# A change to a kernel

A Trainium2 kernel in raw Bass. Each change is traced through the code before it is run; then its result is given, and at the end why.

## The inputs

From the reference program:

~~~python
D_MODEL = 1024
BATCH = 1
SEQ = 1024
DEPTH = 2
ML_HEADS = 4
ML_DK = 64
ML_DV = 128
ML_CHUNK = 64
CONV_K = 4
GLA_HEADS = 4
GLA_DK = 64
GLA_DV = 128
GLA_CHUNK = 64
GLA_LOWRANK = 16
GLA_TAU = 16.0
ML_QK_W = ML_HEADS * ML_DK
ML_V_W = ML_HEADS * ML_DV
GLA_QK_W = GLA_HEADS * GLA_DK
GLA_V_W = GLA_HEADS * GLA_DV
AB_SPLITS = (2 * ML_QK_W, ML_V_W, ML_V_W, ML_HEADS, ML_HEADS, GLA_QK_W, GLA_QK_W, GLA_V_W, GLA_V_W, GLA_LOWRANK)
AB_IN = sum(AB_SPLITS)
AB_OUT = ML_V_W + GLA_V_W
SWA_Q_HEADS = 16
SWA_KV_HEADS = 2
SWA_HEAD_DIM = 64
SWA_GROUP = SWA_Q_HEADS // SWA_KV_HEADS
WINDOW = 128
ROT_DIM = SWA_HEAD_DIM // 4
ROPE_THETA = 500000.0
QKV_W = (SWA_Q_HEADS + 2 * SWA_KV_HEADS) * SWA_HEAD_DIM
N_GROUPS = 4
EXPERTS_PER_GROUP = 8
N_EXPERTS = N_GROUPS * EXPERTS_PER_GROUP
TOP_K = 2
D_FF_EXPERT = 512
MOE_BLOCK = 128
EPS = 1e-6
kernel_name = "hybrid_mlstm_gla_swa_hmoe"
F32 = jnp.float32
~~~

The reference program's inputs, by name, type and shape:

~~~text
x: float32 [1, 1024, 1024]
positions: int32 [1, 1024]
mix_norm: float32 [2, 1024]
ffn_norm: float32 [2, 1024]
final_norm: float32 [1024]
ab_w_in: float32 [1, 1024, 3096]
ab_conv_w: float32 [1, 4, 512]
ab_conv_b: float32 [1, 512]
ml_igate_b: float32 [1, 4]
ml_fgate_b: float32 [1, 4]
ml_head_norm: float32 [1, 512]
gla_w_lr_up: float32 [1, 16, 256]
gla_gate_b: float32 [1, 256]
gla_head_norm: float32 [1, 512]
ab_w_out: float32 [1, 1024, 1024]
swa_w_qkv: float32 [1, 1024, 1280]
swa_b_qkv: float32 [1, 1280]
swa_sinks: float32 [1, 16]
swa_w_o: float32 [1, 1024, 1024]
swa_b_o: float32 [1, 1024]
router_group_w: float32 [2, 1024, 4]
router_group_b: float32 [2, 4]
router_expert_w: float32 [2, 1024, 32]
router_expert_b: float32 [2, 32]
expert_w_gate: float32 [2, 32, 1024, 512]
expert_w_up: float32 [2, 32, 1024, 512]
expert_w_down: float32 [2, 32, 512, 1024]
~~~

## The kernel

This version passes the check below. Parts that the changes do not touch are left out, as marked.

~~~python
from contextlib import ExitStack
import concourse.bass as bass
from concourse import mybir
F32 = mybir.dt.float32
F32R = mybir.dt.float32r
I32 = mybir.dt.int32
U32 = mybir.dt.uint32
ALU = mybir.AluOpType
ACT = mybir.ActivationFunctionType
AX = mybir.AxisListType
ds = bass.ds
P = 128
BANK = 512
EPS = 1e-6
NEG = -1e30
ML_HEADS, GLA_HEADS, DK, DV = 4, 4, 64, 128
# ... lines 17 to 20 left out
Q_HEADS, KV_HEADS, HEAD_DIM, WINDOW = 16, 2, 64, 128
ROT = HEAD_DIM // 4
ROPE_THETA = 500000.0
N_GROUPS, PER_GROUP, TOP_K = 4, 8, 2
N_EXPERTS = N_GROUPS * PER_GROUP
def bc(ap, axis, n):
    a = ap.unsqueeze(axis)
    shape = list(a.shape)
    shape[axis] = n
    return a.broadcast_to(shape)
class Memory:
    def __init__(self, nc, ctx, prefix, keeper=None):
        self.nc, self.ctx, self.prefix, self.sems = nc, ctx, prefix, []
        if keeper is None:
            ctx.callback(self.clear)
        else:
            self.sems = keeper.sems
    def clear(self):
        if self.sems:
            self.nc.clear_and_free_semaphores(self.sems)
            self.nc.all_engine_barrier()
    def sb(self, name, shape, dtype=F32):
        return self.ctx.enter_context(self.nc.sbuf_tensor(f"{self.prefix}_{name}", shape, dtype))
    def ps(self, name, shape, dtype=F32):
        return self.ctx.enter_context(self.nc.psum_tensor(f"{self.prefix}_{name}", shape, dtype))
    def sem(self, name):
        self.sems.append(self.nc.alloc_semaphore(f"{self.prefix}_{name}"))
        return self.sems[-1]
# ... lines 49 to 58 left out
        self.hot, self.top = mem.sb("hot", [P, 2, 2, N_EXPERTS]), mem.sb("top", [P, 2, 8])
        self.rows_u, self.rows_y = mem.sb("rows_u", [P, TABLE], I32), mem.sb("rows_y", [P, TABLE], I32)
        self.late, self.levels = mem.sb("late", [P, 2, 8]), mem.sb("levels", [1, 1], I32)
# ... lines 62 to 65 left out
        self.block_hot, self.work = x[:, 256:768].rearrange("p (k l n) -> p k l n", k=2, l=LEVELS), x[:, 256:320].rearrange("p (k n) -> p k n", k=2)
        self.none, self.table = x[:, 0:256], x[:, 256:512]
        self.both = x[:, 768:1024].rearrange("p (t e) -> p t e", t=8)
# ... lines 69 to 97 left out
        last = v.memset(logits[:, 0, 4:36], 0.0)
    else:
        last = v.tensor_tensor(logits[:, t, 4:36], logits[:, t - 1, 4:36], R.both[:, t - 1], ALU.add)
# ... lines 101 to 121 left out
        last = v.tensor_scalar(R.slot_hot[:, k], c["iota"][:], R.slot[:, k:k + 1], None, ALU.is_equal)
# ... lines 123 to 125 left out
        last = mm(entered, R.slot_hot[:, k], R.block_hot[:, k].rearrange("p l n -> p (l n)"), start=(k == 0), stop=(k == 1))
# ... lines 127 to 148 left out
def split_tensor(mem, name, shape):
    return mem.sb(f"{name}_hi", shape, F32R), mem.sb(f"{name}_lo", shape, F32R)
def experts(nc, keeper, c, A, layer, R, logits, weight, u_rows, y_rows, raw, raw_ready, over, after):
    E, UNITS, RAW, SPLIT = N_EXPERTS, 12, len(raw), 4
    last_pair = E // 2 - 1
    by_partition = lambda name: A[name][layer].rearrange("e (p a k) n -> e a p k n", p=P, a=2)
    w_gate, w_up = by_partition("expert_w_gate"), by_partition("expert_w_up")
    w_down = A["expert_w_down"][layer].rearrange("e (a k p) n -> e a p k n", p=P, a=2)
    with ExitStack() as ctx:
        mem = Memory(nc, ctx, f"exp{layer}", keeper)
        two = lambda name, shape, dt=F32: [mem.sb(f"{name}{j}", shape, dt) for j in range(2)]
# ... lines 160 to 175 stand in the diff
            mem.sem(x) for x in ("hi_ready", "unit_done", "x_turned", "x_hi", "x_cols", "silu_done", "hid_ready",
                                 "hid_turned", "hid_hi", "hid_cols", "y_copied", "y_free"))
# ... lines 178 to 182 left out
        done_count = lambda unit: number(unit) + 1 + SPLIT
        def sync(sp):
# ... lines 185 to 192 left out
            def up_then_down(e, pair, u):
                for half in range(2):
                    load((pair, u + half), w_up[e, half])
# ... lines 196 to 201 stand in the diff
                    up_then_down(e, pair, 6 * q + 2)
                    gate_of(e + 1, pair, 6 * q + 6)
            up_then_down(E - 1, last_pair, 2)
            for half in range(2):
                load((last_pair, 6 + half), w_down[E - 1, half])
        def gpsimd(pool):
            pool.sem_inc(y_free, 1)
            def scatter(e):
                pool.wait_ge(y_copied, e + 2)
                pool.indirect_dma_start(y_rows, bass.IndirectOffsetOnAxis(ap=rows_y[:, e:e + 1], axis=0), y[e % 2][:], None,
                                        bounds_check=2047, oob_is_err=False).then_inc(scattered[e % 2], 16)
            def finish(e):
                pool.wait_ge(scattered[e % 2], 16 * (e // 2) + 16 + 16 * (e % 2))
                pool.sem_inc(y_free, 1)
# ... lines 216 to 225 left out
            pool.indirect_dma_start(y_rows, bass.IndirectOffsetOnAxis(ap=rows_y[:, E - 1:E], axis=0), y[1][:], None,
                                    bounds_check=2047, oob_is_err=False).then_inc(scattered[1], 16)
# ... lines 228 to 230 left out
            for e in range(E - 1):
                scatter(e)
                if e == 0:
                    pool.wait_ge(scattered[1], 16)
                    pool.sem_inc(y_free, 1)
                if e + 4 < E:
# ... lines 237 to 242 stand in the diff
            def turn_x(e, j, pair):
                pe.wait_ge(gathered[j], 16 * pair + 16)
                for k in range(8):
                    last = nc.tensor.transpose(x_turned[:, k], x_rows[j][:, k * P:(k + 1) * P], c["ident"][:])
                last.then_inc(x_turned_s, 1)
            def multiply(unit, x_parts, k0, K, outs, first, last_unit):
# ... lines 249 to 252 left out
                for k in range(K):
                    for n, out in enumerate(outs):
                        cols = slice(n * BANK, (n + 1) * BANK)
# ... lines 256 to 258 left out
                last.then_inc(unit_done, 1)
# ... lines 260 to 266 left out
            def down_of(e, unit):
                pair, u = unit
                pe.wait_ge(hid_cols_s, e + 1)
                pe.wait_ge(y_copied, e + 1)
                for half in range(2):
                    multiply((pair, u + half), (hid_hi, hid_lo), 2 * half, 2, [y_out[:, 0:BANK], y_out[:, BANK:]], half == 0, half == 1)
            def turn_hid(e):
                pe.wait_ge(hid_ready, e + 2)
# ... lines 275 to 292 stand in the diff
                    gate_up(e, (pair, 6 * q))
                    turn_x(e + 1, q, pair + 1)
                    down_of(e - 1, (pair, 6 * q + 4))
                    turn_hid(e)
            gate_up(E - 1, (last_pair, 0))
            down_of(E - 2, (last_pair, 4))
            turn_hid(E - 1)
            down_of(E - 1, (last_pair, 6))
        def scalar(act):
            def make_hi(unit):
                act.wait_ge(raw_ready[raw_slot(unit)], loaded_count(unit))
                act.wait_ge(unit_done, number(unit) + 1)
                nc.scalar.activation(split[split_slot(unit)][0][:], raw[raw_slot(unit)][:], ACT.Copy).then_inc(hi_ready, 1)
            def x_high(e):
                act.wait_ge(x_turned_s, e + 1)
                nc.scalar.activation(x_hi[:], x_turned[:], ACT.Copy).then_inc(x_hi_s, 1)
            def silu_of(e, gate_unit):
                act.wait_ge(unit_done, done_count(gate_unit))
                act.wait_ge(hid_ready, e + 1)
                nc.scalar.activation(silu[:], gate_out[:], ACT.Silu).then_inc(silu_done, 1)
            def hid_high(e):
                act.wait_ge(hid_turned_s, e + 2)
                nc.scalar.activation(hid_hi[:], hid_turned[:], ACT.Copy).then_inc(hid_hi_s, 1)
            def copy_y(e, j, down_unit):
                act.wait_ge(unit_done, done_count(down_unit))
                act.wait_ge(y_free, e + 1)
                nc.scalar.activation(y[j][:], y_out[:], ACT.Copy).then_inc(y_copied, 1)
# ... lines 320 to 346 left out
            make_hi((last_pair, 3))
            make_hi((last_pair, 4))
            silu_of(E - 1, (last_pair, 1))
            for u in range(5, 8):
                make_hi((last_pair, u))
# ... lines 352 to 358 stand in the diff
            dve.sem_inc(hid_ready, 1)
            def make_lo(unit):
                dve.wait_ge(hi_ready, number(unit) + 1)
                hi, lo = split[split_slot(unit)]
                nc.vector.tensor_tensor(lo[:], raw[raw_slot(unit)][:], hi[:].bitcast(F32), ALU.subtract).then_inc(lo_ready[split_slot(unit)], 1)
            def x_low(e):
                dve.wait_ge(x_hi_s, e + 1)
                nc.vector.tensor_tensor(x_lo[:], x_turned[:], x_hi[:].bitcast(F32), ALU.subtract).then_inc(x_cols_s, 1)
            def silu_times_up(e, up_unit):
                dve.wait_ge(unit_done, done_count(up_unit))
                dve.wait_ge(silu_done, e + 1)
                dve.wait_ge(hid_turned_s, e + 1)
                nc.vector.tensor_tensor(hid[:], silu[:], up_out[:], ALU.mult).then_inc(hid_ready, 1)
            def hid_low(e):
                dve.wait_ge(hid_hi_s, e + 1)
                nc.vector.tensor_tensor(hid_lo[:], hid_turned[:], hid_hi[:].bitcast(F32), ALU.subtract).then_inc(hid_cols_s, 1)
# ... lines 375 to 381 left out
            v.tensor_tensor(g_shift[:], logits[:, :, 0:4], bc(g_top[:], 2, 4), ALU.subtract).then_inc(shifted, 1)
# ... lines 383 to 393 left out
            v.reciprocal(weight[:, 0], top[:, 0])
            dve.drain()
# ... lines 396 to 418 stand in the diff
                    for ahead in range(4, 7):
                        make_lo((pair, u + ahead))
                    silu_times_up(e, (pair, u + 3))
                    x_low(e + 1)
                    make_lo((pair, u + 7))
                    make_lo((pair, u + 8))
                    hid_low(e)
# ... lines 426 to 440 stand in the diff
            u = {0: 2, 1: 3, 2: 4, 3: 5, 4: 6, 5: 7}[s]
# ... lines 442 to 449 stand in the diff
    w_up = A["expert_w_up"][layer].rearrange("e (p k) n -> e p k n", p=P)
    w_down = A["expert_w_down"][layer].rearrange("e (k p) n -> e p k n", p=P)
    E = N_EXPERTS
    with ExitStack() as ctx:
        mem = Memory(nc, ctx, f"over{layer}", keeper)
# ... lines 455 to 461 left out
        hid_turned, y_out = mem.ps("hid_turned", [P, 4, P]), mem.ps("y_out", [P, 1024])
        names = ("weights", "gathered", "x_turned_", "x_cols_", "multiplied", "silued", "hid_", "hid_turned_", "hid_cols_", "y_made", "y_copied", "scattered", "stored", "ended")
        s = {n: mem.sem(n) for n in names}
        def each_block(engine, body, first=None, last=None):
            count = engine.value_load(R.levels[0:1, 0:1], min_val=0, max_val=LEVELS - 1)
            with engine.If(count > 0):
# ... lines 468 to 475 left out
                engine.wait_ge(s["ended"], 1)
# ... lines 477 to 507 left out
                    last = nc.tensor.transpose(x_turned[:, k], x_rows[:, k * P:(k + 1) * P], c["ident"][:])
# ... lines 509 to 517 left out
                    last = nc.tensor.transpose(hid_turned[:, k], hid[:, k * P:(k + 1) * P], c["ident"][:])
# ... lines 519 to 545 left out
    X = Stage()
    X.sync, X.gpsimd, X.tensor, X.scalar, X.vector = sync, gpsimd, tensor, scalar, vector
# ... lines 548 to 551 left out
        for half in range(2):
# ... lines 553 to 611 left out
    for layer in range(2):
# ... lines 613 to 615 left out
def fill_patterns(nc, c, pool):
# ... lines 617 to 631 left out
    for slot, (pattern, step), op in ((0, up, ALU.is_gt), (1, down, ALU.is_ge)):
        part = c["swa_add"][:, slot]
# ... lines 634 to 644 left out
def layer0(nc, c, A, h, row_loads, const_loads, logits, router, gate_rows, u_rows, R, raw_ring, ring_ready):
    T, SLOTS, RAW, UNITS = 8, 3, 3, 9
    with ExitStack() as ctx:
        mem = Memory(nc, ctx, "l0")
        arena = mem.sb("arena", [P, 4 * (CONV_K - 1 + 1024) + 4096])
        with ExitStack() as under:
            first = Memory(nc, under, "l0s")
# ... lines 652 to 654 left out
        with ExitStack() as under:
            u_hi, u_lo = split_tensor(Memory(nc, under, "l0u"), "u", [P, T, 8, P])
        with ExitStack() as under:
            first = Memory(nc, under, "l0r")
# ... lines 659 to 661 left out
        with ExitStack() as under:
            first = Memory(nc, under, "l0w")
# ... lines 664 to 679 left out
        rows, junk = [gqk[:, j] for j in range(2)], gqk[:, 2]
# ... lines 681 to 683 left out
        grow, shrink, acc = h[:, 3:5], h[:, 5:7], h[:, 7]
# ... lines 685 to 695 left out
        spread, rstd = small("spread", 8), small("rstd", 8)
        decay_p, g_exp = small("decay_p", 2), mem.sb("g_exp", [P, 2, 16])
        state = mem.sb("state", [P, 2, DV + 1])
        root, scale, square = mem.sb("root", [P, T]), mem.sb("scale", [P, T]), mem.sb("square", [P, DV])
        pairs = [mem.ps(f"pair{j}", [P, 1024]) for j in range(4)]
        bank = lambda n: pairs[n // 2][:, (n % 2) * BANK:(n % 2 + 1) * BANK]
# ... lines 702 to 721 left out
        w_in = A["ab_w_in"][0].rearrange("(k p) n -> k p n", p=P)
# ... lines 723 to 731 left out
        with nc.Block() as block:
# ... lines 733 to 815 left out
                g.tensor_tensor(shifted[:].rearrange("p t h s -> p (t h) s"), bc(c["ident"][:], 1, 32),
                                bc(r[:].rearrange("p t h -> p (t h)"), 2, P), ALU.mult).then_inc(s["diag_made"], 1)
# ... lines 818 to 853 left out
                        last = nc.tensor.transpose(x_turned[t % 2][:, k], rows[t % 2][:, k * P:(k + 1) * P], c["ident"][:])
# ... lines 855 to 898 left out
                        last = nc.tensor.transpose(bank(5)[:, 8 * t:8 * t + 8], if_cols[:, span(t)], c["ident"][32:40, 32:40])
# ... lines 900 to 953 left out
                        nc.tensor.transpose(C_[:, a * P:(a + 1) * P], qk[:, 2 + a, span(t)], c["ident"][:])
                    for a in range(2):
                        last = nc.tensor.transpose(C_[:, 256 + a * P:256 + (a + 1) * P], k_end[t % 2][:, a], c["ident"][:])
# ... lines 957 to 960 left out
                        last = nc.tensor.transpose(AB[:, head * P:(head + 1) * P], prob[:, head * P:(head + 1) * P], c["ident"][:])
# ... lines 962 to 1022 left out
                        last = nc.tensor.transpose(Q_[:, (k % 4) * P:(k % 4 + 1) * P], h[:, u, k * P:(k + 1) * P], c["ident"][:])
# ... lines 1024 to 1046 left out
                        last = nc.tensor.transpose(Q_[:, (k % 4) * P:(k % 4 + 1) * P], h[:, u, k * P:(k + 1) * P], c["ident"][:])
# ... lines 1048 to 1299 left out
                def w_high(k):
                    act.wait_ge(w_ready[k], 16)
                    a.activation(w_hi[:, k], w_raw[:, k], ACT.Copy, scale=c["y_gain"][:, k:k + 1]).then_inc(s["w_hi_made"], 1)
# ... lines 1303 to 1378 left out
            def _(dve):
# ... lines 1380 to 1403 left out
                    v.tensor_copy(dst, bank(n % 4)).then_inc(s["taken"], 1)
# ... lines 1405 to 1523 left out
                for half in range(2):
                    part = slice(DK * half, DK * (half + 1))
# ... lines 1526 to 1592 left out
                def out_low(u, half):
                    part = slice(4 * half, 4 * half + 4)
                    dve.wait_ge(s["o_hi_made"], 2 * u + half + 1)
                    v.tensor_tensor(o_lo[:, part], chunks(Q_), o_hi[:, part].bitcast(F32), ALU.subtract).then_inc(s["o_lo_made"], 1)
                def residual(u, b):
                    dve.wait_ge(s["o_made"], 2 * u + b + 1)
                    dve.wait_ge(x_back[u % SLOTS], 16 * (u // SLOTS + 1))
                    part = slice(b * BANK, (b + 1) * BANK)
# ... lines 1601 to 1693 left out
def layer1(nc, keeper, before, c, A, h, weight, y_rows, logits, router, u_rows, R, raw_ring, ring_ready, S):
    n_q, n_kv, half = Q_HEADS * HEAD_DIM, KV_HEADS * HEAD_DIM, ROT // 2
    n_qk, n_heads = n_q + n_kv, Q_HEADS + KV_HEADS
    GROUPS, PER, T = 4, 4, 8
    LAST = GROUPS * T
    OUT = PER * HEAD_DIM
    with ExitStack() as ctx:
        mem = Memory(nc, ctx, "l1", keeper)
# ... lines 1702 to 1706 left out
        w_kv = raw_ring[5][:].rearrange("p (k n) -> p k n", k=8)
# ... lines 1708 to 1711 left out
        with ExitStack() as under:
            late = Memory(nc, under, "l1k", keeper).sb("late", [P, 3, 1024])
        keys, vals = mem.sb("keys", [P, KV_HEADS, T + 1, P]), mem.sb("vals", [P, T, n_kv])
        row_a = mem.sb("row_a", [P, n_qk + n_kv])
        first_mask = mem.sb("first_mask", [P, 2, P])
        mem.sb("pad", [P, 256])
        with ExitStack() as under:
# ... lines 1719 to 1725 stand in the diff
        half_sin, ang, turns = (mem.sb(x, [P, T, half]) for x in ("half_sin", "ang", "turns"))
        positions, pos = mem.sb("positions", [P, T], I32), mem.sb("pos", [P, T])
        root, scale, neg_sinks = mem.sb("root", [P, T]), mem.sb("scale", [P, T]), mem.sb("neg_sinks", [P, Q_HEADS])
        top, neg_top, total, sink_part = ([mem.sb(f"{x}{j}", [P, PER]) for j in range(2)] for x in ("top", "neg_top", "total", "sink_part"))
        inv = [mem.sb(f"inv{j}", [P, PER]) for j in range(3)]
        R.scratch(late[:, 2], turning[:, 0:384])
# ... lines 1732 to 1734 left out
        u_hi, u_lo = ([chunks(split_work[first + 2 * j][:]) for j in range(2)] for first in (3, 4))
# ... lines 1736 to 1742 left out
        scores, out = [w[:, 0:2 * BANK] for w in wide], [w[:, 2 * BANK:] for w in wide]
        k_turn = [w[:, n_qk + n_kv:n_qk + n_kv + P] for w in wide]
# ... lines 1745 to 1754 left out
        s = {n: mem.sem(n) for n in names}
        w_ready, y_ready, stored = ([mem.sem(f"{n}{j}") for j in range(k)] for n, k in (("w_ready", 4), ("y_ready", 3), ("stored", 3)))
        w_in, w_o = A["swa_w_qkv"][0].rearrange("(k p) n -> p k n", p=P), A["swa_w_o"][0].rearrange("(k p) n -> p k n", p=P)
# ... lines 1758 to 1764 left out
        def w_high(act, u):
            act.wait_ge(w_ready[u], 16)
            before.until_last_unit(act, 4 + u // 2)
# ... lines 1768 to 1782 stand in the diff
            v.tensor_copy(pos[:], positions[:])
            dve.drain()
            for i in range(half):
                frequency = float(np.float32(ROPE_THETA) ** np.float32(-2.0 * i / ROT))
                v.tensor_scalar(ang[:, :, i], pos[:], frequency, None, ALU.mult)
            dve.drain()
            v.tensor_scalar(turns[:], ang[:], 1.0 / (2 * math.pi), to_whole, ALU.mult, ALU.add)
            dve.drain()
            v.tensor_scalar(turns[:], turns[:], -to_whole, None, ALU.add)
            for part in (part1, part2, part3):
                dve.drain()
                v.scalar_tensor_tensor(ang[:], turns[:], -part, ang[:], ALU.mult, ALU.add)
            dve.drain()
            v.tensor_scalar(ang[:], ang[:], math.pi * 0.9999999, -math.pi * 0.9999999, ALU.min, ALU.max)
            v.tensor_scalar(neg_sinks[:], c["sinks"][:], -1.0, None, ALU.mult)
            dve.drain()
# ... lines 1799 to 1818 stand in the diff
                if t == 2:
                    sp.wait_ge(s["rows_in"], 1)
# ... lines 1821 to 1826 left out
            sp.wait_ge(s["taken"], 2 * T)
# ... lines 1828 to 1834 left out
                    load_first_units(sp, A, 1, raw_ring, ring_ready)
            for j, n in enumerate((3, 3, 2)):
# ... lines 1837 to 1844 stand in the diff
            g.memset(first_mask[:, 0], NEG)
            g.tensor_copy(first_mask[:, 1], c["swa_add"][:, 1]).then_inc(s["cleared"], 1)
            def rotate(t):
                heads = q[:, t].rearrange("p (h d) -> p h d", d=HEAD_DIM)
                t1, t2 = heads[:, :, 0:half], heads[:, :, half:ROT]
                cos_, sin_ = bc(cos[:, t], 1, n_heads), bc(sin[:, t], 1, n_heads)
                pool.wait_ge(s["taken"], 2 * t + 2)
# ... lines 1852 to 1860 left out
                pool.sem_inc(s["rotated"], 1)
# ... lines 1862 to 1870 left out
            g.tensor_tensor(router[:], router[:], bc(c["ffn_gain1"], 2, 36), ALU.mult).then_inc(s["router_scaled"], 1)
        def tensor(pe):
            def turn_u(t):
                pe.wait_ge(s["combined"], t + 1)
# ... lines 1875 to 1877 left out
                    last = nc.tensor.transpose(turned[:, k], h[:, t, k * P:(k + 1) * P], c["ident"][:])
                last.then_inc(s["u_turned"], 1)
            def split_product(out_cols, hi, lo, w_done, part=range(8)):
                for k in part:
                    if w_done is not None:
                        pe.wait_ge(s["w_split"], w_done + k // 2)
                    for b in range(2):
                        cols = slice(b * BANK, (b + 1) * BANK)
                        for n, (x, w) in enumerate(((hi, w_hi), (hi, w_lo), (lo, w_hi))):
# ... lines 1887 to 1910 stand in the diff
                    turn_first_queries()
                split_product(scores[j], u_hi[j], u_lo[j], w_done, range(5, 8))
                if t >= 1:
                    turn_k(t - 1, k_turn[(t - 1) % 2])
                if t == 0:
                    pe.wait_ge(s["kv_scaled"], 1)
# ... lines 1917 to 1923 left out
                    last = nc.tensor.transpose(turned[:, k], q[:, 0, k * P:(k + 1) * P], c["ident"][:])
                last.then_inc(s["q_turned"], 1)
            def turn_k(t, dst):
# ... lines 1927 to 1929 left out
                nc.tensor.transpose(dst, q[:, t, n_q:n_qk], c["ident"][:]).then_inc(s["k_turned"], 1)
            def score(G):
# ... lines 1932 to 1934 left out
                else:
                    pe.wait_ge(s["taken"], 2 * (T - 1 + G))
# ... lines 1937 to 1942 left out
                for i in range(2):
                    for odd in range(2):
                        part = slice(HEAD_DIM * odd, HEAD_DIM * (odd + 1))
# ... lines 1946 to 1961 left out
                        last = nc.tensor.transpose(turned[:, 2 * i + b if n else i], p_of[:, i, b], c["ident"][:])
# ... lines 1963 to 1990 left out
                    last = nc.tensor.transpose(turned[:, k], q[:, t, k * P:(k + 1) * P], c["ident"][:])
                last.then_inc(s["o_turned"], 1)
            def project_out(t, b, part=range(8)):
                cols = slice(b * BANK, (b + 1) * BANK)
# ... lines 1995 to 2010 left out
                    last = nc.tensor.transpose(out[half][:, (k % 4) * P:(k % 4 + 1) * P], h[:, t, k * P:(k + 1) * P], c["ident"][:])
# ... lines 2012 to 2072 left out
        def scalar(act):
# ... lines 2074 to 2101 left out
            def copy_turned(G):
# ... lines 2103 to 2106 left out
                a.activation(prob_t[:, 0:n * P].rearrange("p (k q) -> p k q", k=n), turned[:, 0:n], ACT.Copy).then_inc(s["prob_copied"], 1)
            def out_high(t):
# ... lines 2109 to 2111 left out
                a.activation(o_hi[t % 2], turned[:], ACT.Copy).then_inc(s["o_hi_made"], 1)
            def h_root(t):
# ... lines 2114 to 2116 left out
                a.activation(root[:, t:t + 1], c["sums"][:, t:t + 1], ACT.Sqrt, bias=c["eps"][:], scale=1.0 / 1024).then_inc(s["h_rooted"], 1)
            def router_cols(t, n):
                act.wait_ge(s["r_turned"], 2 * t + n + 1)
                if t >= 1 and n == 0:
                    act.wait_ge(s["r_made"], t)
# ... lines 2122 to 2127 stand in the diff
            for t in range(1, T):
                root_of(t)
# ... lines 2130 to 2132 left out
            a.activation(q_cols[0], turned[:], ACT.Copy).then_inc(s["q_copied"], 1)
# ... lines 2134 to 2152 left out
        def vector(dve):
            v = nc.vector
            def cosines():
# ... lines 2156 to 2160 left out
                dve.sem_inc(s["tables"], 1)
            def rows_in(t):
                j = y_slot(t)
# ... lines 2164 to 2174 stand in the diff
                dve.drain()
            def w_low(u):
                dve.wait_ge(s["w_hi_made"], u + 1)
                before.until_last_unit(dve, 6 + u // 2)
                for k in (2 * u, 2 * u + 1):
                    last = v.scalar_tensor_tensor(w_lo[:, k], w_in_raw[u][:, k % 2], c["mix_gain1"][:, k:k + 1], w_hi[:, k].bitcast(F32), ALU.mult, ALU.subtract)
                last.then_inc(s["w_split"], 1)
            def w_o_low(u):
                dve.wait_ge(s["w_hi_made"], u + 5)
                pair = slice(2 * u, 2 * u + 2)
                v.tensor_tensor(w_lo[:, pair], w_raw[:, pair], w_hi[:, pair].bitcast(F32), ALU.subtract).then_inc(s["w_split"], 1)
            def u_low(t):
                dve.wait_ge(s["hi_made"], t + 1)
                v.tensor_tensor(u_lo[t % 2], turned[:], u_hi[t % 2].bitcast(F32), ALU.subtract).then_inc(s["lo_made"], 1)
            def take_qkv(t):
# ... lines 2190 to 2192 left out
                v.scalar_tensor_tensor(q[:, t], wide[t % 2][:, 0:n_qk], scale[:, t:t + 1], row_a[:, 0:n_qk], ALU.mult, ALU.add).then_inc(s["taken"], 1)
                v.scalar_tensor_tensor(vals[:, t], wide[t % 2][:, n_qk:n_qk + n_kv], scale[:, t:t + 1], row_a[:, n_qk:], ALU.mult, ALU.add)\
                    .then_inc(s["taken"], 1)
            def store_keys(t, src):
                dve.wait_ge(s["k_turned"], t + 1)
                for kv in range(KV_HEADS):
                    for odd in range(2):
                        last = v.tensor_copy(keys[HEAD_DIM * odd:HEAD_DIM * (odd + 1), kv, t + 1], src[HEAD_DIM * kv:HEAD_DIM * (kv + 1)])
                last.then_inc(s["keys_made"], 1)
# ... lines 2202 to 2235 left out
            def residual(t, b):
                part = slice(b * BANK, (b + 1) * BANK)
# ... lines 2238 to 2279 left out
                take_entries(v, R, t, last_entered)
                dve.drain()
# ... lines 2282 to 2288 stand in the diff
            cosines()
            rows_in(1)
            for t in range(T):
# ... lines 2292 to 2306 stand in the diff
                    denominators(0)
                mask(G)
# ... lines 2309 to 2337 left out
            place_late(T - 1)
            dve.wait_ge(s["counted"], 1)
# ... lines 2340 to 2348 stand in the diff
        diag, gain, junk = mem.sb("diag", [P, T, 2, P]), mem.sb("gain", [P, 1024]), mem.sb("junk", [P, 1024])
        scale, root = mem.sb("scale", [P, T]), mem.sb("root", [P, T])
        mem.sb("pad", [P, 3 * 4096 - 2 * T])
        y += [mem.sb(f"y{j}", [P, 2, 1024]) for j in range(6, T)]
        acc = [mem.ps(f"acc{j}", [P, 1024]) for j in range(ACC)]
# ... lines 2354 to 2359 stand in the diff
            before.until_rows_stored(sp)
            for t in range(T):
                if t < 6:
                    before.until_slot_read(sp, t)
                sp.dma_start(y[t][:], y_rows[256 * t:256 * t + 256, :].rearrange("(p k) d -> p k d", k=2)).then_inc(y_ready[t], 16)
# ... lines 2365 to 2370 left out
        def tensor(pe):
            mm = nc.tensor.matmul
            def rows(t):
                if t == 0:
                    pe.wait_ge(diag_made, 1)
# ... lines 2376 to 2399 stand in the diff
            act.drain()
        def vector_early(dve):
            pass
        def scalar(act):
            for t in range(T):
                act.wait_ge(combined, t + 1)
                nc.scalar.activation(junk[:], h[:, t], ACT.Square, accum_out=c["sums"][:, t:t + 1])
# ... lines 2407 to 2412 stand in the diff
            def normed(t):
                if t == 0:
                    dve.wait_ge(gain_ready, 16)
                dve.wait_ge(rooted, t + 1)
# ... lines 2417 to 2428 stand in the diff
    y_rows = nc.dram_tensor("y_rows", (2048, 1024), F32, kind="Internal").ap()
    with ExitStack() as ctx:
        mem = Memory(nc, ctx, "base")
        h = mem.sb("h", [P, 8, 1024])
        logits, router, weight = mem.sb("logits", [P, 8, 36]), mem.sb("router", [P, 8, 36]), mem.sb("weight", [P, 2, 8])
        R = Routing(mem)
        c, row_loads, const_loads = make_constants(nc, mem, A)
        ring_ready = [[mem.sem(f"ring{layer}_ready{j}") for j in range(6)] for layer in range(2)]
# ... lines 2437 to 2440 left out
        with ExitStack() as life:
            keeper, second = Memory(nc, life, "mid"), Stage()
            first = moe(nc, keeper, c, A, 0, R, logits, weight, u_rows, y_rows, raw, ring_ready[0], second)
            layer1(nc, keeper, first, c, A, h, weight, y_rows, logits, router, u_rows, R, raw, ring_ready[1], second)
            run_both(nc, first, second)
        with ExitStack() as life:
            keeper, second = Memory(nc, life, "end"), Stage()
            first = moe(nc, keeper, c, A, 1, R, logits, weight, u_rows, y_rows, raw, ring_ready[1], second)
# ... lines 2449 to 2468 left out
~~~

## The check

Each version is built for the chip and then run in the instruction-level simulator with its race detector on. The run must end, and the outputs must be finite and agree with the reference within bounds. A version can fail by a data race, a semaphore race, a deadlock, NaN or inf, wrong values, a read of memory that it has not written, or a refusal by the build. The simulator fills memory that was never written with NaN and refuses most reads of bytes that still belong to an earlier tile.

## Change 1, to the kernel above

~~~diff
--- before.py
+++ after.py
@@ -160,16 +160,21 @@
         split = [split_tensor(mem, f"w{s}", [P, 2048]) for s in range(SPLIT)]
         x_rows = two("x_rows", [P, 1024])
         x_hi, x_lo = split_tensor(mem, "x", [P, 8, P])
-        y, hot = two("y", [P, 1024]), mem.sb("hot", [P, 8, P])
+        weighted, tiles = layer == 1, 8 if layer == 1 else 1
+        y = two("y", [P, 1024])
+        with ExitStack() as under:
+            last_parts = Memory(nc, under, f"exp{layer}l", keeper).sb("last_parts", [P, 1024])
+        (last_hi, last_lo), hot = split_tensor(mem, "last", [P, 1024]), mem.sb("hot", [P, 8, P], F32R)
         hid_hi, hid_lo = split_tensor(mem, "hid", [P, 4, P])
         silu, hid = mem.sb("silu", [P, BANK]), mem.sb("hid", [P, BANK])
         rows_u, rows_y = R.rows_u, R.rows_y
         g_top, g_sum, g_shift, top = mem.sb("g_top", [P, 8]), mem.sb("g_sum", [P, 8]), mem.sb("g_shift", [P, 8, 4]), mem.sb("top", [P, 2, 8])
-        late, w_last, token, tokens = mem.sb("late", [P, 2, 8]), mem.sb("w_last", [P, 8]), mem.sb("token", [P, 1]), mem.sb("tokens", [P, 8])
+        late, w_last, token, tokens, w_slot = mem.sb("late", [P, 2, 8]), mem.sb("w_last", [P, 8]), mem.sb("token", [P, 1]), mem.sb("tokens", [P, 8]), mem.sb("w_slot", [P, 1])
         x_turned = mem.ps("x_turned", [P, 8, P])
         gate_out, up_out = mem.ps("gate_out", [P, BANK]), mem.ps("up_out", [P, BANK])
         hid_turned, y_out = mem.ps("hid_turned", [P, 4, P]), mem.ps("y_out", [P, 1024])
         zeroed, shifted, powered, diag_made, spread = (mem.sem(x) for x in ("zeroed", "shifted", "powered", "diag_made", "spread"))
+        last_hi_made, last_made = mem.sem("last_hi_made"), mem.sem("last_made")
         gathered, scattered = ([mem.sem(f"{name}{j}") for j in range(2)] for name in ("gathered", "scattered"))
         lo_ready = [mem.sem(f"lo_ready{s}") for s in range(SPLIT)]
         hi_ready, unit_done, x_turned_s, x_hi_s, x_cols_s, silu_done, hid_ready, hid_turned_s, hid_hi_s, hid_cols_s, y_copied, y_free = (
@@ -196,6 +201,7 @@
                 for half in range(2):
                     load((pair, u + 2 + half), w_down[e - 1, half])
             over.sync(sp)
+            after.sync_early(sp)
             with sp.Fori(0, last_pair) as pair:
                 for q in range(2):
                     e = 2 * pair + 1 + q
@@ -237,6 +243,9 @@
                     gather(e + 4)
                 if e >= 1:
                     finish(e - 1)
+            if not weighted:
+                after.until_first_tile(pool)
+                scatter(E - 1)
         def tensor(pe):
             pe.sem_inc(unit_done, SPLIT)
             pe.sem_inc(hid_turned_s, 1)
@@ -275,18 +284,20 @@
                 for k in range(4):
                     last = nc.tensor.transpose(hid_turned[:, k], hid[:, k * P:(k + 1) * P], c["ident"][:])
                 last.then_inc(hid_turned_s, 1)
+            x_diag = [last_parts[:, half * BANK:(half + 1) * BANK] for half in range(2)]
             def spread_weights():
                 pe.wait_ge(diag_made, 1)
                 for half in range(2):
                     last = nc.tensor.matmul(y_out[:, half * BANK:(half + 1) * BANK], c["ones"][:],
-                                            hot[:, 4 * half:4 * half + 4].rearrange("p t n -> p (t n)"), start=True, stop=True)
+                                            x_diag[half], start=True, stop=True)
                 last.then_inc(spread, 1)
             over.tensor(pe)
             turn_x(0, 0, 0)
             gate_up(0, (-1, 8))
             turn_x(1, 1, 0)
             turn_hid(0)
-            spread_weights()
+            if weighted:
+                spread_weights()
             with pe.Fori(0, last_pair) as pair:
                 for q in range(2):
                     e = 2 * pair + 1 + q
@@ -352,7 +363,11 @@
             copy_y(E - 2, 0, (last_pair, 5))
             hid_high(E - 1)
             after.scalar_early(act)
-            copy_y(E - 1, 1, (last_pair, 7))
+            act.wait_ge(unit_done, done_count((last_pair, 7)))
+            nc.scalar.activation(last_hi[:], y_out[:], ACT.Copy, scale=w_slot[:] if weighted else 1.0).then_inc(last_hi_made, 1)
+            if not weighted:
+                act.wait_ge(last_made, 1)
+                copy_y(E - 1, 1, (last_pair, 7))
         def vector(dve):
             for s in range(SPLIT):
                 dve.sem_inc(lo_ready[s], 1)
@@ -396,23 +411,30 @@
             v.tensor_tensor(weight[:, 1], weight[:, 0], top[:, 1], ALU.mult)
             for u in range(12, 15):
                 make_lo((-1, u))
-            silu_times_up(0, (-1, 11))
-            x_low(1)
-            hid_low(0)
+            dve.drain()
             v.tensor_tensor(late[:], weight[:], R.late[:], ALU.mult)
             v.tensor_copy(token[:], rows_u[:, E - 1:E])
             dve.drain()
             v.tensor_tensor(w_last[:], late[:, 0], late[:, 1], ALU.add)
             v.tensor_scalar(tokens[:], c["limits"][:, 0:8], -1.0, token[:], ALU.mult, ALU.add)
             dve.drain()
-            for t in range(8):
-                last = v.tensor_scalar(hot[:, t], c["ident"][:], w_last[:, t:t + 1], None, ALU.mult)
-            last.then_inc(diag_made, 1)
+            for t in range(tiles):
+                v.tensor_scalar(hot[:, t], c["iota"][:], tokens[:, t:t + 1], None, ALU.is_equal)
+            if weighted:
+                for t in range(8):
+                    last = v.tensor_scalar(last_parts[:, t * P:(t + 1) * P], c["ident"][:], w_last[:, t:t + 1], None, ALU.mult)
+                last.then_inc(diag_made, 1)
+            silu_times_up(0, (-1, 11))
+            x_low(1)
+            hid_low(0)
+            if not weighted:
+                dve.sem_inc(y_copied, 1)
             make_lo((0, 3))
-            dve.wait_ge(spread, 1)
-            for t in range(8):
-                last = v.scalar_tensor_tensor(hot[:, t], c["iota"][:], tokens[:, t:t + 1], y_out[:, t * P:(t + 1) * P], ALU.is_equal, ALU.mult)
-            last.then_inc(y_copied, 1)
+            if weighted:
+                dve.wait_ge(spread, 1)
+                v.tensor_tensor(last_parts[:], hot[:].bitcast(F32).rearrange("p t n -> p (t n)"), y_out[:], ALU.mult).then_inc(y_copied, 1)
+                dve.drain()
+                v.tensor_reduce(w_slot[:], last_parts[:], AX.X, ALU.add)
             with dve.Fori(0, last_pair) as pair:
                 for q in range(2):
                     e, u = 2 * pair + 1 + q, 6 * q
@@ -426,15 +448,28 @@
                     make_lo((pair, u + 9))
             for u in range(4, 7):
                 make_lo((last_pair, u))
-            after.vector_early(dve)
             silu_times_up(E - 1, (last_pair, 3))
             make_lo((last_pair, 7))
             hid_low(E - 1)
+            after.vector_early(dve)
+            dve.wait_ge(last_hi_made, 1)
+            if weighted:
+                last = v.scalar_tensor_tensor(last_lo[:], y_out[:], w_slot[:], last_hi[:].bitcast(F32), ALU.mult, ALU.subtract)
+            else:
+                last = v.tensor_tensor(last_lo[:], y_out[:], last_hi[:].bitcast(F32), ALU.subtract)
+            last.then_inc(last_made, 1)
         def until_last_rows(engine):
-            engine.wait_ge(y_copied, E + 1)
+            engine.wait_ge(last_made, 1)
+        def multiply_last(t, outs, first):
+            for out, cols in zip(outs, (slice(0, BANK), slice(BANK, 1024))):
+                for n, part in enumerate((last_hi, last_lo)):
+                    last = nc.tensor.matmul(out, hot[:, t], part[:, cols], start=(first and n == 0), stop=(n == 1))
+            return last
         def until_rows_stored(engine):
             engine.wait_ge(scattered[0], 16 * (E // 2))
             engine.wait_ge(scattered[1], 16 * (E // 2))
+        def until_all_stored(engine):
+            engine.wait_ge(scattered[1], 16 * (E // 2) + 16)
         def until_last_unit(engine, u):
             engine.wait_ge(unit_done, done_count((last_pair, u)))
         def until_slot_read(engine, s):
@@ -442,8 +477,8 @@
             engine.wait_ge(lo_ready[split_slot((0, u))], lo_count((last_pair, u)))
     X = Stage()
     X.sync, X.gpsimd, X.tensor, X.scalar, X.vector = sync, gpsimd, tensor, scalar, vector
-    X.hot, X.y_last, X.until_last_rows, X.until_rows_stored, X.until_last_unit, X.until_slot_read = (
-        hot, y[1], until_last_rows, until_rows_stored, until_last_unit, until_slot_read)
+    X.w_last, X.multiply_last, X.until_last_rows, X.until_rows_stored, X.until_all_stored, X.until_last_unit, X.until_slot_read = (
+        w_last, multiply_last, until_last_rows, until_rows_stored, until_all_stored, until_last_unit, until_slot_read)
     return X
 def experts_over(nc, keeper, c, A, layer, R, u_rows, y_rows):
     w_gate = A["expert_w_gate"][layer].rearrange("e (p k) n -> e p k n", p=P)
@@ -1719,7 +1754,7 @@
             first = Memory(nc, under, "l1s", keeper)
             split_work = [first.sb(f"work{j}", [P, 1024], F32R) for j in range(7)]
         work = [mem.sb(f"work{j}", [P, 1024]) for j in range(7)]
-        work, split_work = [[x[n] for n in (0, 2, 1, 3, 4, 5, 6)] for x in (work, split_work)]
+        work, split_work = [[x[n] for n in (3, 4, 0, 5, 6, 1, 2)] for x in (work, split_work)]
         turning = mem.sb("turning", [P, 2 * n_heads * half + 2 * T * half])
         rot1, rot2 = (turning[:, j * n_heads * half:(j + 1) * n_heads * half].rearrange("p (h n) -> p h n", n=half) for j in range(2))
         cos, sin = (turning[:, (2 * n_heads + j * T) * half:(2 * n_heads + (j + 1) * T) * half].rearrange("p (t n) -> p t n", n=half) for j in range(2))
@@ -1768,15 +1803,19 @@
             for k in (2 * u, 2 * u + 1):
                 last = nc.scalar.activation(w_hi[:, k], w_in_raw[u][:, k % 2], ACT.Copy, scale=c["mix_gain1"][:, k:k + 1])
             last.then_inc(s["w_hi_made"], 1)
+        def sync_early(sp):
+            sp.dma_start(positions[:], A["positions"][0].rearrange("(t p) -> p t", p=P), allow_slow_non_contiguous=True).then_inc(s["pos_ready"], 16)
+        def until_first_tile(pool):
+            pool.wait_ge(y_ready[0], 16)
         def scalar_early(act):
             a = nc.scalar
+            w_high(act, 0)
+            w_high(act, 1)
             act.wait_ge(s["reduced"], 1)
             a.activation(sin[:], ang[:], ACT.Sin)
             a.activation(half_sin[:], ang[:], ACT.Sin, scale=0.5)
             act.drain()
             act.sem_inc(s["sines"], 1)
-            w_high(act, 0)
-            w_high(act, 1)
         def vector_early(dve):
             v = nc.vector
             dve.wait_ge(s["pos_ready"], 16)
@@ -1799,20 +1838,21 @@
             dve.sem_inc(s["reduced"], 1)
         def sync(sp):
             def load_y(t):
+                if t == 1:
+                    before.until_all_stored(sp)
                 if t in (1, 2):
                     sp.wait_ge(s["w_split"], t + 2)
                 elif t >= 3:
-                    sp.wait_ge(s["rows_in"], t - 1)
+                    sp.wait_ge(s["combined"], t - 1)
                 sp.dma_start(y[y_slot(t)], y_rows[256 * t:256 * t + 256, :].rearrange("(p k) d -> p k d", k=2)).then_inc(y_ready[y_slot(t)], 16)
-            sp.dma_start(positions[:], A["positions"][0].rearrange("(t p) -> p t", p=P), allow_slow_non_contiguous=True).then_inc(s["pos_ready"], 16)
             for u in range(4):
                 before.until_slot_read(sp, u)
                 sp.dma_start(w_in_raw[u], w_in[:, 2 * u:2 * u + 2, 0:1024]).then_inc(w_ready[u], 16)
-            before.until_slot_read(sp, 5)
-            sp.dma_start(w_kv, w_in[:, :, n_q:]).then_inc(s["kv_ready"], 16)
             before.until_slot_read(sp, 4)
             before.until_rows_stored(sp)
             load_y(0)
+            before.until_slot_read(sp, 5)
+            sp.dma_start(w_kv, w_in[:, :, n_q:]).then_inc(s["kv_ready"], 16)
             sp.dma_start(row_a[:], broadcast_row(A["swa_b_qkv"][0], P)).then_inc(s["bias_ready"], 16)
             for t in range(1, T):
                 load_y(t)
@@ -1837,8 +1877,6 @@
                 sp.wait_ge(stored[j], 16 * n)
         def gpsimd(pool):
             g = nc.gpsimd
-            pool.wait_ge(s["kv_ready"], 16)
-            g.tensor_tensor(w_kv, w_kv, bc(c["mix_gain1"][:], 2, 2 * n_kv), ALU.mult).then_inc(s["kv_scaled"], 1)
             before.until_last_rows(pool)
             before.until_rows_stored(pool)
             g.memset(keys[:, :, 0], 0.0)
@@ -1887,24 +1925,16 @@
                             last = nc.tensor.matmul(out_cols[:, cols], x[:, k], w[:, k, cols], start=(k == 0 and n == 0), stop=(k == 7 and n == 2))
                 return last
             def last_rows(t):
-                if t == 0:
-                    before.until_last_rows(pe)
-                if t >= 2:
-                    pe.wait_ge(s["taken"], 2 * t - 2)
-                for b in range(2):
-                    cols = slice(b * BANK, (b + 1) * BANK)
-                    last = nc.tensor.matmul(scores[t % 2][:, cols], before.hot[:, t], before.y_last[:, cols], start=True, stop=True)
-                last.then_inc(s["last_in"], 1)
+                before.until_last_rows(pe)
+                before.multiply_last(t, [scores[0][:, 0:BANK], scores[0][:, BANK:]], True).then_inc(s["last_in"], 1)
             def project(t):
                 j = t % 2
                 if t >= 2:
+                    pe.wait_ge(s["taken"], 2 * t - 2)
                     pe.wait_ge(s["keys_made"], t - 1)
                 pe.wait_ge(s["lo_made"], t + 1)
                 w_done = 1 if t == 0 else None
-                split_product(scores[j], u_hi[j], u_lo[j], w_done, range(2))
-                if t + 1 < T:
-                    last_rows(t + 1)
-                split_product(scores[j], u_hi[j], u_lo[j], w_done, range(2, 5))
+                split_product(scores[j], u_hi[j], u_lo[j], w_done, range(5))
                 if t + 1 < T:
                     turn_u(t + 1)
                 else:
@@ -2122,6 +2152,10 @@
                 a.activation(r_cols[:, 4 * n:4 * n + 4], out[n].rearrange("p (k q) -> p k q", k=4), ACT.Copy).then_inc(s["r_cols_made"], 1)
             w_high(act, 2)
             w_high(act, 3)
+            act.wait_ge(s["kv_ready"], 16)
+            for k in range(8):
+                last = a.activation(w_kv[:, k], w_kv[:, k], ACT.Copy, scale=c["mix_gain1"][:, k:k + 1])
+            last.then_inc(s["kv_scaled"], 1)
             u_high(0)
             u_copy(0)
             root_of(0)
@@ -2164,11 +2198,11 @@
                 dve.wait_ge(y_ready[j], 16 * ((t - 1) // 2 + 1) if t else 16)
                 v.scalar_tensor_tensor(h[:, t], y[j][:, 0], weight[:, 0, t:t + 1], h[:, t], ALU.mult, ALU.add)
                 dve.drain()
-                v.scalar_tensor_tensor(h[:, t], y[j][:, 1], weight[:, 1, t:t + 1], h[:, t], ALU.mult, ALU.add).then_inc(s["rows_in"], 1)
+                v.scalar_tensor_tensor(h[:, t], y[j][:, 1], weight[:, 1, t:t + 1], h[:, t], ALU.mult, ALU.add).then_inc(s["rows_in" if t == 0 else "combined"], 1)
+            def last_in():
+                dve.wait_ge(s["last_in"], 1)
                 dve.drain()
-            def combine(t):
-                dve.wait_ge(s["last_in"], t + 1)
-                v.tensor_tensor(h[:, t], h[:, t], scores[t % 2], ALU.add).then_inc(s["combined"], 1)
+                v.scalar_tensor_tensor(h[:, 0], scores[0], before.w_last[:, 0:1], h[:, 0], ALU.mult, ALU.add).then_inc(s["combined"], 1)
             def scale_of(t):
                 dve.wait_ge(s["rooted"], t + 1)
                 v.reciprocal(scale[:, t:t + 1], root[:, t:t + 1])
@@ -2282,7 +2316,7 @@
             w_low(0)
             w_low(1)
             rows_in(0)
-            combine(0)
+            last_in()
             w_low(2)
             u_low(0)
             w_low(3)
@@ -2292,15 +2326,14 @@
                 if t >= 1:
                     take_qkv(t - 1)
                 if t + 1 < T:
-                    combine(t + 1)
                     u_low(t + 1)
                 if 2 * t + 2 < T:
                     rows_in(2 * t + 2)
                 scale_of(t)
+                if t >= 1:
+                    store_keys(t - 1, k_turn[(t - 1) % 2])
                 if 2 * t + 3 < T:
                     rows_in(2 * t + 3)
-                if t >= 1:
-                    store_keys(t - 1, k_turn[(t - 1) % 2])
             take_qkv(T - 1)
             for G in range(3):
                 if G == 2:
@@ -2340,9 +2373,10 @@
             take_levels(v, dve, c, R, counted)
             take_late_entries(T - 1)
             make_tables(v, dve, R)
-    S.sync, S.gpsimd, S.tensor, S.scalar, S.vector, S.scalar_early, S.vector_early = sync, gpsimd, tensor, scalar, vector, scalar_early, vector_early
+    S.sync, S.gpsimd, S.tensor, S.scalar, S.vector, S.sync_early, S.scalar_early, S.vector_early = sync, gpsimd, tensor, scalar, vector, sync_early, scalar_early, vector_early
+    S.until_first_tile = until_first_tile
 def finish(nc, keeper, before, c, A, h, weight, y_rows, out, S):
-    T, ACC = 8, 4
+    T, ACC, both = 8, 4, (2, 4, 6)
     with ExitStack() as ctx:
         mem = Memory(nc, ctx, "finish", keeper)
         y = [mem.sb(f"y{j}", [P, 2, 1024]) for j in range(6)]
@@ -2354,6 +2388,8 @@
         y_ready = [mem.sem(f"y_ready{j}") for j in range(T)]
         diag_made, summed, combined, rooted, gain_ready, made, stored = (
             mem.sem(x) for x in ("diag_made", "summed", "combined", "rooted", "gain_ready", "made", "stored"))
+        def sync_early(sp):
+            pass
         def sync(sp):
             before.until_last_unit(sp, 4)
             sp.dma_start(gain[:], broadcast_row(A["final_norm"], P)).then_inc(gain_ready, 16)
@@ -2376,24 +2412,21 @@
                 if t >= ACC:
                     pe.wait_ge(combined, t - ACC + 1)
                 pe.wait_ge(y_ready[t], 16)
-                for k in range(2):
+                for k in (0, 1) if t in both else (1,):
                     for b in range(2):
                         cols = slice(b * BANK, (b + 1) * BANK)
-                        mm(acc[t % ACC][:, cols], diag[:, t, k], y[t][:, k, cols], start=(k == 0), stop=False)
+                        mm(acc[t % ACC][:, cols], diag[:, t, k], y[t][:, k, cols], start=(k == 0 or t not in both), stop=False)
             def last_rows(t):
                 if t == 0:
                     before.until_last_rows(pe)
-                for b in range(2):
-                    cols = slice(b * BANK, (b + 1) * BANK)
-                    last = mm(acc[t % ACC][:, cols], before.hot[:, t], before.y_last[:, cols], start=False, stop=True)
-                last.then_inc(summed, 1)
+                before.multiply_last(t, [acc[t % ACC][:, 0:BANK], acc[t % ACC][:, BANK:]], False).then_inc(summed, 1)
             for t in range(T):
                 rows(t)
                 last_rows(t)
         def scalar_early(act):
             before.until_last_unit(act, 5)
             for t in range(T):
-                for k in range(2):
+                for k in (0, 1) if t in both else (1,):
                     last = nc.scalar.activation(diag[:, t, k], c["ident"][:], ACT.Copy, scale=weight[:, k, t:t + 1])
             last.then_inc(diag_made, 1)
             nc.scalar.activation(root[:, 0:1], c["eps"][:], ACT.Sqrt)
@@ -2407,6 +2440,11 @@
                 act.drain()
                 nc.scalar.activation(root[:, t:t + 1], c["sums"][:, t:t + 1], ACT.Sqrt, bias=c["eps"][:], scale=1.0 / 1024).then_inc(rooted, 1)
         def vector(dve):
+            def rows(t):
+                if t not in both:
+                    dve.wait_ge(y_ready[t], 16)
+                    nc.vector.scalar_tensor_tensor(h[:, t], y[t][:, 0], weight[:, 0, t:t + 1], h[:, t], ALU.mult, ALU.add)
+                    dve.drain()
             def combine(t):
                 dve.wait_ge(summed, t + 1)
                 nc.vector.tensor_tensor(h[:, t], h[:, t], acc[t % ACC][:], ALU.add).then_inc(combined, 1)
@@ -2417,12 +2455,16 @@
                 nc.vector.reciprocal(scale[:, t:t + 1], root[:, t:t + 1])
                 dve.drain()
                 nc.vector.scalar_tensor_tensor(h[:, t], h[:, t], scale[:, t:t + 1], gain[:], ALU.mult, ALU.mult).then_inc(made, 1)
+            rows(0)
+            rows(1)
             combine(0)
             for t in range(T):
+                if t + 2 < T:
+                    rows(t + 2)
                 if t + 1 < T:
                     combine(t + 1)
                 normed(t)
-    S.sync, S.gpsimd, S.tensor, S.scalar, S.vector, S.scalar_early, S.vector_early = sync, gpsimd, tensor, scalar, vector, scalar_early, vector_early
+    S.sync, S.gpsimd, S.tensor, S.scalar, S.vector, S.sync_early, S.scalar_early, S.vector_early = sync, gpsimd, tensor, scalar, vector, sync_early, scalar_early, vector_early
 def program(nc, A, out):
     u_rows = nc.dram_tensor("u_rows", (1024, 1024), F32, kind="Internal").ap()
     gate_rows = nc.dram_tensor("gate_rows", (1024, 1024), F32, kind="Internal").ap()
~~~

### Trace

1. Hunks in order.
- Experts allocation: adds `last_parts` aliased under `last_hi`, makes `hot` F32R, adds `w_slot`, `last_hi_made`, `last_made`.
- Sync: calls `after.sync_early`.
- Pool: layer 0 gets `scatter(E - 1)` after `until_first_tile`.
- PE: `spread_weights` reads `last_parts`, layer 1 only.
- ACT: the last copy becomes `last_hi`; layer 0 also keeps `copy_y`.
- DVE: one-hot `hot`, `w_slot`, `last_lo`; `vector_early` moves later.
- Helpers: `multiply_last`, `until_all_stored`.
- Layer 1: the `work` order changes; positions load moves early; `w_high` goes before the sines; `load_y` waits on `combined`; KV scaling moves from Pool to ACT; last rows are multiplied for tile 0 only; `rows_in` increments `combined`; `store_keys` moves.
- `finish`: for tiles outside `both`, DVE adds the k=0 rows.

2. Values. Can tile 0 count the last expert twice? The early Pool scatter sends `y[1]` to the rows of column `E - 1`, counted in `scattered[1]`; the `zeroed` semaphore suggests zeros, though the fill is not printed. Tile 0 is loaded before the real scatter, so `rows_in(0)` adds zero rows there, and `last_in` adds `scores[0] * w_last[:, 0:1]`. Tiles 1 to 7 load after the scatter and take the ordinary weights. Each contribution is counted once. In layer 1, the ones product gives `y_out[slot, 128t+n] = w_last[n, t]`; multiplying by `hot` and reducing over 1024 columns gives the slot's weight, and `multiply_last` needs no further weight.

3. Scatter counts, E=32. `scattered[1]`: 16 for the initial scatter, plus 15 odd experts 1 to 29, is 256 = `16 * (E // 2)`. `scattered[0]`: 16 even experts, 256. The added scatter brings the odd one to 272, which is `until_all_stored`. Can its increments satisfy a wait for 256? It is issued after `y_ready[0]` reaches 16, and that load followed SP's `until_rows_stored`, so 256 was already reached. Pool's own later wait also finds it reached.

4. `y_copied`: one DVE increment, then 32 copies, makes 33; `scatter(31)` waits 33. `y_free`: 1 + 1 + `finish(0..29)` is 32; `copy_y(31)` waits 32. `finish(29)` waits for 16*14+16+16 = 256, so y[1] is free before it is rewritten. DRAM: tile 0's read ends before the scatter, and `load_y(1)` waits 272.

5. Is there a cycle at the tail? ACT: `hid_high(31)`, `w_high(0)`, `w_high(1)`, then `reduced`. DVE: `silu_times_up`, `make_lo(7)`, `hid_low(31)`, `vector_early`, `last_hi_made`. `hid_low` needs `hid_high`, which is earlier on ACT. The `w_high` calls need raw slots already read and unit 4. PE's `down_of(31)` needs `hid_cols_s` 32 and `y_copied` 32, both supplied. ACT reads `y_out` first, DVE reads after `last_hi_made`, and ACT reads again after `last_made`: no ACT/DVE bank overlap. The chain ends.

6. `combined`: `last_in` gives 1, `rows_in(1)` 2. DVE loop t=0 adds tiles 2 and 3, t=1 tiles 4 and 5, t=2 tiles 6 and 7. `turn_u(t)` waits t+1. `load_y(3)` waits 2, meaning tile 1's slot is read; `load_y(7)` waits 6, tile 5's. The printed `sp.wait_ge(s["rows_in"], 1)` is still met. Waits in the omitted lines cannot be checked.

7. `store_keys(t - 1)` before `rows_in(2t + 3)`: at t=1 it needs `turn_k(0)`, behind `turn_u(2)` on PE, which wants `combined` 3; t=0 already left 4. At t=3 all eight tiles are in. No cycle. `project` now has the `taken` wait for t>=2, and `project(0)` waits for `lo_made` 1, which follows DVE's read of `scores[0]`.

8. KV scaling: ACT waits `kv_ready`; SP loads it after `load_y(0)`, which needs nothing from this ACT step. A [P,256] slice with a [P,1] scale in SBUF is legal. PE waits `kv_scaled` in `project(0)`.

9. SBUF aliasing. If `w_hi` and `w_lo` cover the 64 KiB of `split` (their allocation is left out), then keys, vals, row_a, first_mask and pad take 9216+4096+5120+1024+1024 = 20480 bytes, so the raw work buffers start at 84 KiB. Experts now hold y1 at 84, last_hi 88, last_lo 92, hot 96, hid parts 100, silu/hid 104, small tensors including `w_last` at 108. The new order gives work[0]=hot, [1]=hid parts, [2]=y1, [3]=silu/hid, [4]=small tensors, [5]=last_hi, [6]=last_lo.

10. Does `u_lo[0]` (work[4]) destroy `w_last`? DVE runs `last_in` before `u_low(0)`. `u_hi[1]`/`u_lo[1]` cover last_hi/last_lo, written after `turn_u(1)`, later on PE than `last_rows(0)`. work[0] and work[2] have users in omitted lines. `turning` and `positions` start past 112 KiB, above the experts' roughly 108.5 KiB, so the early positions load misses them; `over`'s own extent is not printed. `finish` puts y6 at 64 KiB and y7 at 72 KiB, and last_hi to hot lie above both.

11. `last_parts` against `last_hi`: the former is last read by the reduce before the loop, the latter is written at the end, ordered through the hid chain. `w_slot` reaches ACT the same way. The Trainium skill warns that a same-engine read after write is unsafe without a wait; `dve.drain()` stands between the product and the reduce, after `weight`, and before `w_last` and `tokens` are read.

12. PSUM. In layer 0, ACT's `copy_y(E - 1)` reads `y_out` after `last_made`, while PE passes the same semaphore. By declaration order `y_out` takes banks 5 and 6 if packed from zero. `wide` has two three-bank tensors and `turned` two banks. With `turned` first, `scores[0]` is banks 2 and 3, `turned` 0 and 1, and `wide[1]` is 5 to 7, first written in `project(1)`, after `hi_made` 2, later than `copy_y` on ACT. With `wide` first, `turned` would be 6 and 7 and `turn_u(0)` would have no printed order against the ACT read. The allocation is left out. The skill page on PSUM makes a same-bank PE write and ACT read a collision.

13. `finish`: `start` is true at k=1 for tiles outside `both`, k=0 inside. acc2 and acc3 cover `y_out`, but `rows(2)` follows `last_rows(0)`, which waits `last_made`; layer 1 has no later ACT copy. DVE `rows(t + 2)` precedes `combine(t + 2)` with a drain. Unwritten `diag` parts are never read. F32R one-hot against F32R parts is a matched pair.

14. Weighing: no printed line shows a failure. The riskiest new access is ACT's late read of `y_out` beside PE's first layer-1 transposes, closed only if `turned` lies outside banks 5 and 6; next is y1 under work[2], held for h-dependent users by `until_all_stored`. The counts and the order changes agree, so a pass is forecast, with a bank race as the alternative.

Verdict before the run: it passes the check (chance of passing: 70 in 100).

### Result

The version passed the check. It also gave the right result on a Trainium2 chip.

## Why change 1 passed

A near version failed with a data race:

~~~text
PsumBankConflict: PSUM bank conflict (core 0): DVE READ(exp0_y_out) and the earlier Activation READ(exp0_y_out) both use PSUM bank 5, partitions 0-31, and nothing orders them: the earlier instruction is Activation instruction #738 and engine DVE is only synchronized with Activation instructions through #737.
Prior Instruction I-8891 : ACT Activation wait:S[exp0_y_free]>=32 out=[dt.float32@exp0_y1_set:[[1024, 128], [1, 1024]]] in=[dt.float32@exp0_y_out_set:[[1024, 128], [1, 1024]], 0, 1, 0] func=ActivationFunctionType.Copy  update:S[exp0_y_copied]++1
[cut]
~~~

From that version to this one:

~~~diff
--- before.py
+++ after.py
@@ -367,4 +367,5 @@
             nc.scalar.activation(last_hi[:], y_out[:], ACT.Copy, scale=w_slot[:] if weighted else 1.0).then_inc(last_hi_made, 1)
             if not weighted:
+                act.wait_ge(last_made, 1)
                 copy_y(E - 1, 1, (last_pair, 7))
         def vector(dve):
@@ -1926,5 +1927,5 @@
             def last_rows(t):
                 before.until_last_rows(pe)
-                before.multiply_last(t, [scores[1][:, 0:BANK], scores[1][:, BANK:]], True).then_inc(s["last_in"], 1)
+                before.multiply_last(t, [scores[0][:, 0:BANK], scores[0][:, BANK:]], True).then_inc(s["last_in"], 1)
             def project(t):
                 j = t % 2
@@ -2202,5 +2203,5 @@
                 dve.wait_ge(s["last_in"], 1)
                 dve.drain()
-                v.scalar_tensor_tensor(h[:, 0], scores[1], before.w_last[:, 0:1], h[:, 0], ALU.mult, ALU.add).then_inc(s["combined"], 1)
+                v.scalar_tensor_tensor(h[:, 0], scores[0], before.w_last[:, 0:1], h[:, 0], ALU.mult, ALU.add).then_inc(s["combined"], 1)
             def scale_of(t):
                 dve.wait_ge(s["rooted"], t + 1)
~~~

The place most easily broken is the layer-0 tail, where `y_out` is read three times: ACT into `last_hi`, DVE in `last = v.tensor_tensor(last_lo[:], y_out[:], last_hi[:].bitcast(F32), ALU.subtract)`, and ACT again in `copy_y(E - 1, 1, (last_pair, 7))`. The near version ordered only the first pair, through `last_hi_made`. Its message names the unordered pair: the DVE read against Activation instruction #738, which waits on `exp0_y_free` >= 32 and writes `exp0_y1`, both on bank 5. Here `act.wait_ge(last_made, 1)` holds that copy until the DVE read has completed. The PSUM skill page states the deciding rule: two engines on one bank and quadrant collide, reads against reads included.

With that wait, `last_made` releases ACT's copy as well as PE, which already waited on it in `last_rows`. The near diff also moves the product from `scores[1]` to `scores[0]`. The likely reason is that `scores[1]` shares banks with `y_out`; its allocation is not printed, and the wait with `scores[1]` kept was not run. In layer 1 the `if not weighted` branch is absent, so no second ACT read exists. This version passed the check and gave the right result on the chip.

The trace in hindsight. The forecast was right. Step 5 decided the named pair: "ACT reads `y_out` first, DVE reads after `last_hi_made`, and ACT reads again after `last_made`". Step 12 found the companion risk between PE and ACT but left it open, since the placement of `turned` and `wide` is left out; the pass settles it for the checker. Its placement of `y_out` in banks 5 and 6 agrees with the message on bank 5. The counts recompute: `scattered[1]` 256 then 272, `y_copied` 33, `y_free` 32, 20480 bytes before the work buffers. Steps 2, 6, 9, 10 and 12 rested partly on left-out lines.

To carry over. When a change adds a second engine's read of a PSUM tile that is also copied out, order every pair of reads by different engines on one bank and quadrant, as here by semaphore. Then check which engines the same semaphore releases, and which banks they touch next.
